# A change to a kernel

A Trainium2 kernel in raw Bass. Each change is traced through the code before it is run; then its result is given, and at the end why.

## The inputs

From the reference program:

~~~python
D_MODEL = 2048
BATCH = 1
SEQ = 256
DEPTH = 1
DIFF_HEADS = 8
DIFF_D = 64
NSA_HEADS = 8
NSA_KV = 2
NSA_GROUP = NSA_HEADS // NSA_KV
NSA_DK = 128
NSA_DV = 128
CMP_LEN = 32
CMP_STRIDE = 16
CMP_HIDDEN = 256
SLC_LEN = 64
SLC_TOPK = 16
WINDOW = 512
N_BUCKETS = 32
MAX_DISTANCE = 128
D_FF = 5632
CONV_W = 3
Q_BLOCK = 128
EPS = 1e-6
NEG = -1e30
FORCE = 1e30
TINY = 1e-30
DIFF_QK = DIFF_HEADS * 2 * DIFF_D
DIFF_V = DIFF_HEADS * 2 * DIFF_D
NSA_Q = NSA_HEADS * NSA_DK
NSA_K = NSA_KV * NSA_DK
NSA_V = NSA_KV * NSA_DV
N_GATES = NSA_HEADS * 3
SPLIT_SIZES = (DIFF_QK, DIFF_QK, DIFF_V, NSA_Q, NSA_K, NSA_V, NSA_K, NSA_V, NSA_K, NSA_V, N_GATES)
IN_COLS = 2 * DIFF_QK + DIFF_V + NSA_Q + 3 * (NSA_K + NSA_V) + N_GATES
MIX_WIDTH = DIFF_HEADS * 2 * DIFF_D + NSA_HEADS * NSA_DV
N_MIXERS = 2
N_A_LAYERS = (DEPTH + N_MIXERS - 1) // N_MIXERS
N_B_LAYERS = DEPTH // N_MIXERS
HGRN_EXPAND = 128
HGRN_HEADS = D_MODEL // HGRN_EXPAND
HGRN_KEY_DIM = HGRN_HEADS * HGRN_EXPAND
def setup_inputs(seed=0):
    out = dict(first_inputs(seed))
    for name, value in second_inputs(seed + 1).items():
        if name != "x":
            out[name + "_2"] = value
    return out
def setup_inputs(seed=0):
    import zlib
    import numpy as np
    out = dict(_drawn_inputs(seed))
    spreads = {}
    factors = {'lambda_q2': 51.384,
     'cmp_pos_k': 8.0,
     'conv_b': 5.499,
     'hgrn_gnorm_2': 16.437,
     'norm_pre_mix_2': 3.585,
     'norm_post_mix_2': 4.931,
     'norm_pre_ffn_2': 4.331,
     'norm_post_ffn_2': 23.139}
    for name, (base, spread) in spreads.items():
        noise = np.random.default_rng([zlib.crc32(name.encode()), seed]).standard_normal(out[name].shape)
        drawn = base * np.exp(spread * noise) if base else spread * noise
        out[name] = __import__('jax').numpy.asarray(drawn.astype(out[name].dtype))
    for name, factor in factors.items():
        out[name] = (out[name] * factor).astype(out[name].dtype)
    return out
~~~

## The kernel

This version passes the check below. Parts that the changes do not touch are left out, as marked.

~~~python
import math
from contextlib import ExitStack
import concourse.bass as bass
from concourse import mybir
ALU = mybir.AluOpType
ACT = mybir.ActivationFunctionType
F32 = mybir.dt.float32
F32R = mybir.dt.float32r
U8 = mybir.dt.uint8
AX = mybir.AxisListType
P = 128
S = 256
NT = S // P
D = 2048
KT = D // P
GC = 512
CK = 2
RING = 4
CPG = KT // CK
F = 5632
FT = F // P
DCH = FT // CK
NG = D // GC
FG = F // GC
EPS = 1e-6
NEG = -1e30
TINY = 1e-30
DIFF_H, NSA_H, NSA_KV = 8, 8, 2
NSA_GROUP = NSA_H // NSA_KV
DV, KC, VC, KS, VS, KW, VW = 2048, 4096, 4352, 4608, 4864, 5120, 5376
G0 = 5632
NGATE = 24
IN1 = G0 // GC
CMP_L, CMP_STRIDE, HID = 32, 16, 256
NC_ = (S - CMP_L) // CMP_STRIDE + 1
NCG = NSA_KV * NC_
CMP_LPC = CK * GC // HID
CMP_CH = CMP_L // CMP_LPC
LAM_INIT = 0.8 - 0.6 * math.exp(-0.3 * 0)
TOEP = 3 * P - 1
N_BUCKETS = 32
HPG = GC // P
HJ = D // GC
HGRP = 5
RC = ((0, 0), (1, 0), (0, 1), (1, 1))
SC = ((0, 0), (0, 1), (1, 1), (1, 0))
S_RAW = (0, 2, 3, None, None, 2, 3)
S_A = (0, 6, 1, 4, 3, 5, 2)
S_SGS = (2, 5, 9, 10)
SPLIT_IN_UP = (2, 5)
R_SGS = tuple(sg for sg in range(FG) if sg not in S_SGS)
DOWN_ORDER = (0, 1, 2, 3, 5, 4, 9, 6, 10, 7, 8)
# ... lines 53 to 60 stand in the diff
        self.n, self.i, self.sg, self.j, self.m, self.last = n, i, sg, j, m, last
        self.summed = sg in S_SGS
def down_steps():
    steps = []
    for i in range(NPAIR):
        for p, sg in enumerate(DOWN_ORDER):
            m0 = 4 * (i * FG + p)
            for j in range(7 if sg in S_SGS else 4):
                q = S_RAW[j] if sg in S_SGS else j
                steps.append(Step(len(steps), i, sg, j, None if q is None else m0 + q, p == FG - 1))
    return steps
DOWN = down_steps()
N_DOWN = len(DOWN)
M_DOWN = 4 * FG * NPAIR
SLOTS = 2 * RING
SLOT = [m % SLOTS if m < M_DOWN - SLOTS else m % RING for m in range(M_DOWN)]
TURN = [SLOT[:m].count(SLOT[m]) for m in range(M_DOWN)]
BEFORE = [max([k for k in range(m) if SLOT[k] == SLOT[m]], default=None) for m in range(M_DOWN)]
MAIN_TURNS, MORE_TURNS = SLOT.count(0), SLOT.count(RING)
LAST_MORE = max(d.n for d in DOWN if d.m is not None and SLOT[d.m] >= RING)
DOWN_FIRST_SUM = next(d.n for d in DOWN if d.summed)
assert DOWN_ORDER[0] in R_SGS and DOWN_ORDER[1] in R_SGS and DOWN_ORDER[-1] in R_SGS and DOWN_ORDER[-2] in R_SGS
assert DOWN_ORDER[-3] in S_SGS
FREED = {d.m: d.n for d in DOWN}
PAIR_END = [max(d.n for d in DOWN if d.i == i) + 1 for i in range(NPAIR)]
SUM_END = [max(d.n for d in DOWN if d.i == i and d.summed) + 1 for i in range(NPAIR)]
SUMS = {}
for d in DOWN:
    if d.summed and d.j == 0:
        SUMS[d.i, d.sg] = 4 * len(SUMS)
N_SUMS = 4 * len(SUMS)
SECOND = {d.m + 1: SUMS[d.i, d.sg] for d in DOWN if d.summed and d.j == 0}
SUM_AT = {d.n: d for d in DOWN if d.summed and d.j == 0}
T_KC, T_VC, T_DQ, T_DK, T_NQ, T_KS, T_KW = 0, 2, 4, 12, 20, 28, 30
def bass_two_blocks(nc, T):
    with ExitStack() as ctx:
        def sb(name, shape, dt=F32, where=ctx):
            return where.enter_context(nc.sbuf_tensor(name, shape, dt))
        made = {}
        def sem(name):
            if name not in made:
                made[name] = ctx.enter_context(nc.semaphore(name))
            return made[name]
        raw = sb("raw", [P, RING, CK * GC])
        whi = sb("whi", [P, RING, CK * GC], F32R)
        wlo = sb("wlo", [P, RING, CK * GC], F32R)
        with ExitStack() as r:
            x = sb("x", [P, NT, D], where=r)
        more = sb("more", [P, RING, CK * GC])
        ident = sb("ident", [P, P])
        gains = sb("gains", [P, 4, KT])
        taps = sb("taps", [P, 2, 4, 2 * FT])
        rstd = sb("rstd", [P, 4, NT])
        prs = sb("prs", [P, 4, NT])
        prime = sb("prime", [P, 1])
        uprow = sb("uprow", [P, S])
        upones = sb("upones", [P, P])
        psq = sb("psq", [P, 4, NT, NG])
        edge = sb("edge", [P, 1])
        sb("pad256", [P, 64])
        with ExitStack() as r:
            ybuf = sb("ybuf", [P, NT, D], where=r)
            hhi = sb("hhi", [P, 4 * len(R_SGS), S], F32R, r)
            hlo = sb("hlo", [P, 4 * len(R_SGS), S], F32R, r)
            parts = [sb(f"parts{j}", [P, 2, 14, P], F32R, r) for j in range(len(SPLIT_IN_UP))]
            h9 = sb("h9", [P, 4, S], where=r)
        hidden, psums = {9: h9}, {}
        for j, sg in enumerate(SPLIT_IN_UP):
            with ExitStack() as r:
                sb(f"hold_h{sg}", [P, NT * D + 8 * len(R_SGS) * S + j * 28 * P + 6 * P], where=r)
                hidden[sg] = sb(f"h{sg}", [P, 4, S], where=r)
                sb(f"hold_s{sg}", [P, 6 * P], where=r)
                psums[sg] = sb(f"psums{sg}", [P, 8, P], where=r)
        with ExitStack() as r:
            ut = [sb(f"ut{j}", [P, 4, S], where=r) for j in range(2)]
            cvg = sb("cvg", [P, 4, S], where=r)
            cvu = sb("cvu", [P, 4, S], where=r)
        with ExitStack() as r:
            sqj = sb("sqj", [P, D], where=r)
        with ExitStack() as r:
# ... lines 141 to 234 left out
        for name, chunks, groups in (("in1", IN1 * CPG + 2 * CMP_CH, IN1), ("out1", NG * CPG, NG),
                                     ("up1", 2 * FG * CPG, 2 * FG), ("down1", N_DOWN, NG),
                                     ("in2", HJ * HGRP * CPG, HJ * HGRP), ("out2", NG * CPG, NG),
                                     ("up2", 2 * FG * CPG, 2 * FG), ("down2", N_DOWN, NG)):
# ... lines 239 to 295 left out
        def s_load(sp, ph, i, per, c, src, kk=CK):
# ... lines 297 to 387 left out
        def back_load(sp, ph, w):
            for m in range(M_DOWN):
                i, p, q = m // (4 * FG), m // 4 % FG, m % 4
# ... lines 391 to 399 left out
                    sp.wait_ge(sem("sums"), ub[ph] + SECOND[BEFORE[m]] + 2)
# ... lines 401 to 569 left out
                act.wait_ge(sem("sums"), ub[ph] + SUMS[d.i, d.sg] + d.j - 2)
# ... lines 571 to 576 left out
            dve.tensor_tensor(wlo[:, d.n % RING, :], source7(d), whi[:, d.n % RING, :].bitcast(F32),
                              ALU.subtract).then_inc(lo_done, 1)
        def weight_sum(dve, ph, d, which):
            s0 = ub[ph] + SUMS[d.i, d.sg]
            b11, b12, b22, b21 = (down_slot(d.m + q) for q in range(4))
            if which == 1:
                down_landed(dve, ph, d.m)
                down_landed(dve, ph, d.m + 1)
                dve.tensor_tensor(SUM1, b11, b12, ALU.add).then_inc(sem("sums"), 1)
            if which == 3:
                down_landed(dve, ph, d.m + 2)
                dve.tensor_tensor(sum3(d), b12, b22, ALU.add).then_inc(sem("sums"), 1)
            if which == 2:
                dve.wait_ge(sem("sums"), s0 + 1)
                dve.tensor_tensor(b22, b22, SUM1, ALU.add).then_inc(sem("sums"), 1)
            if which == 4:
                dve.wait_ge(sem("sums"), s0 + 3)
                dve.tensor_tensor(b21, b21, b22, ALU.add).then_inc(sem("sums"), 1)
        def c1_act(act, ph, k, t, nxt):
            act.wait_ge(sem("pre_sums"), 4 * NPAIR * (DOWNS.index(ph) + 1))
            if t:
                act.wait_ge(chunk_used, cb[ph] + PAIR_END[NPAIR - 1] - 2)
            else:
                act.wait_ge(sem("down_c1"), DOWNS.index(ph) + 1)
            act.activation(P5B if t else P6B, cols(ph, 0)[:, t, :], ACT.Square, accum_out=psq[:, k, t, NG - 2:NG - 1])\
               .then_inc(sem("down_c1sq"), 1)
        def back_act(act, ph, k, nxt):
            for d in DOWN[TAIL_HI:]:
                down_hi(act, ph, d)
                for (n, sg), step in SEVEN_ACT.items():
                    if d.n == n:
                        seven_act(act, ph, sg, step)
                if d.n == SUM_END[d.i] - 3:
                    act.wait_ge(lo_done, cb[ph] + SUM_END[d.i] - 3)
                    act.activation(Q7, P1B, ACT.Copy).then_inc(sem("down_p1"), 1)
                if d.n in (PAIR_END[0] + 1, PAIR_END[0] + 3):
                    back_group_act(act, ph, k, 0, (d.n - PAIR_END[0]) // 2)
            end = cb[ph] + N_DOWN
            if nxt:
                s_hi(act, nxt, 0, 0, 0)
                c1_act(act, ph, k, 0, nxt)
                c1_act(act, ph, k, 1, nxt)
                s_hi(act, nxt, 0, 0, 1)
                last_act(act, ph, k, 0, end)
                s_hi(act, nxt, 0, 0, 2)
                last_act(act, ph, k, 1, end)
            else:
                c1_act(act, ph, k, 0, nxt)
                last_act(act, ph, k, 0, end)
                c1_act(act, ph, k, 1, nxt)
                last_act(act, ph, k, 1, end)
        def sums_c2(dve, ph, i):
            at = NPAIR * DOWNS.index(ph) + i + 1
            dve.wait_ge(sem("down_p1"), at)
            dve.wait_ge(chunk_used, cb[ph] + SUM_END[i] - 1)
            dve.tensor_tensor(U7, P6B, Q7, ALU.subtract).then_inc(sem("combined"), 1)
            dve.wait_ge(sem("combined"), 4 * at - 3)
            dve.tensor_tensor(W7, U7, P5B, ALU.subtract).then_inc(sem("combined"), 1)
            dve.wait_ge(sem("combined"), 4 * at - 2)
            dve.tensor_tensor(cols(ph, 1)[:, 0, :], cols(ph, 1)[:, 0, :], W7, ALU.add).then_inc(sem("pre_sums"), 1)
            dve.tensor_tensor(V7, W7, P7B, ALU.subtract).then_inc(sem("combined"), 1)
            dve.wait_ge(sem("combined"), 4 * at - 1)
            dve.tensor_tensor(cols(ph, 1)[:, 1, :], cols(ph, 1)[:, 1, :], V7, ALU.add).then_inc(sem("pre_sums"), 1)
        def sums_c1(dve, ph, i):
            at = NPAIR * DOWNS.index(ph) + i + 1
            dve.wait_ge(chunk_used, cb[ph] + SUM_END[i] + 2)
            dve.tensor_tensor(cols(ph, 0)[:, 0, :], cols(ph, 0)[:, 0, :], Q7, ALU.add).then_inc(sem("pre_sums"), 1)
            dve.tensor_tensor(M7, P7B, U7, ALU.subtract).then_inc(sem("combined"), 1)
            dve.wait_ge(sem("combined"), 4 * at - 0)
            dve.tensor_tensor(cols(ph, 0)[:, 1, :], cols(ph, 0)[:, 1, :], M7, ALU.add).then_inc(sem("pre_sums"), 1)
        def down_rest(dve, ph, k, t):
            dve.wait_ge(sem("down_c1sq"), NT * DOWNS.index(ph) + t + 1)
            dve.tensor_reduce(prs[:, k, t:t + 1], psq[:, k, t, 0:NG - 1], AX.X, ALU.add).then_inc(sem("rest"), 1)
            dve.wait_ge(sem("rest"), REST[ph] + 2 * t + 1)
            dve.tensor_scalar(prs[:, k, t:t + 1], prs[:, k, t:t + 1], 1.0 / D, EPS, ALU.mult, ALU.add)\
               .then_inc(sem("rest"), 1)
        def c1_y(dve, ph, t, gain_row):
            c = slice((NG - 2) * GC, (NG - 1) * GC)
            dve.wait_ge(sem("gain"), GAINS[ph, NPAIR - 1])
            dve.wait_ge(sem("down_c1sq"), NT * DOWNS.index(ph) + t + 1)
# ... lines 657 to 668 stand in the diff
                if d.n + 1 in SUM_AT:
                    weight_sum(dve, ph, SUM_AT[d.n + 1], 1)
                for back, which in ((0, 3), (1, 2), (2, 4)):
                    if d.n - back in SUM_AT:
                        weight_sum(dve, ph, SUM_AT[d.n - back], which)
                if d.n in (PAIR_END[0], PAIR_END[0] + 2):
                    back_group_dve(dve, ph, (d.n - PAIR_END[0]) // 2, gain_row)
                if d.n == SUM_END[d.i] + 1:
                    sums_c2(dve, ph, d.i)
                if d.n == SUM_END[d.i] + 4:
                    sums_c1(dve, ph, d.i)
            add = add_rows(dve, ph, k)
            if nxt:
                down_rest(dve, ph, k, 0)
                down_rest(dve, ph, k, 1)
                s_lo(dve, nxt, 0, 0, 0)
                c1_y(dve, ph, 0, gain_row)
                c1_y(dve, ph, 1, gain_row)
                unroot_dve(dve, ph, k, 0)
                add(0, 0)
                add(1, 0)
                s_lo(dve, nxt, 0, 0, 1)
                unroot_dve(dve, ph, k, 1)
                add(0, 1)
                last_y(dve, ph, k, 0, gain_row)
                add(1, 1)
                last_y(dve, ph, k, 1, gain_row)
            else:
                down_rest(dve, ph, k, 0)
                unroot_dve(dve, ph, k, 0)
                add(0, 0)
                add(1, 0)
                c1_y(dve, ph, 0, gain_row)
                last_y(dve, ph, k, 0, gain_row)
                down_rest(dve, ph, k, 1)
                add(2, 0)
                c1_y(dve, ph, 1, gain_row)
                add(3, 0)
                last_y(dve, ph, k, 1, gain_row)
                unroot_dve(dve, ph, k, 1)
                for q in range(NG):
                    add(q, 1)
        def add_rows(dve, ph, k):
            def add(q, t):
                c = slice(q * GC, (q + 1) * GC)
                if ph in ub:
                    dve.wait_ge(sem("x_back"), 16 * NT * (DOWNS.index(ph) + 1))
                if ph in ub and q >= NG - 2:
                    dve.wait_ge(group_free if t else sem(f"{ph}_y"), gb[ph] + NG if t else 6)
                elif q == NG - 1 and t == 0:
                    dve.wait_ge(sem(f"{ph}_y"), NT * (NG - 1) + 1)
                elif q == NG - 1 and t == 1:
                    dve.wait_ge(group_free, gb[ph] + NG)
                dve.scalar_tensor_tensor(out=x[:, t, c], in0=ybuf[:, t, c], scalar=prs[:, k, t:t + 1],
                                         in1=x[:, t, c], op0=ALU.mult, op1=ALU.add)\
                   .then_inc(sem(f"{ph}_x"), 1)
            return add
        def x_ready(ph):
            def wait(e, q, t=None):
                e.wait_ge(sem(f"{ph}_x"), 2 * q + 2 if t is None else 2 * t + q + 1)
            return wait
        BODY = 2 * CPG
        def up_load(sp, ph, w):
            def body(i):
                for c in range(BODY):
                    s_load(sp, ph, i, BODY, c, w_tile(w, CK * (c % CPG), i * GC + c // CPG * F))
            with sp.Fori(0, FG) as i:
                body(i)
        def up_pe(pe, ph, src_ready):
            def body(i, first):
                for c in range(BODY):
                    if c % CPG == 0 and not first:
                        group(pe, gb[ph] + c // CPG + i * 2)
                    if first:
                        lead_pe(pe, ph, c, x, src_ready)
                    if first and c == 0:
                        pe.wait_ge(group_free, gb[ph])
                    products_turned(pe, cb[ph] + c + i * BODY, c % RING, c // CPG, CK * (c % CPG),
                                    ph if first and c < CPG else None, sem(f"{ph}_row") if first and c == CPG else None)
                    if first and c == CPG - 1:
# ... lines 749 to 753 left out
            with pe.Fori(1, FG) as i:
                body(i, False)
        def up_act(act, ph, b, x_sem, x_count):
# ... lines 757 to 797 left out
            for i in range(FG):
                body(i, i == 0)
            for c in range(TAIL_HI):
                down_hi(act, DOWNS[b], DOWN[c])
                if c == 1:
                    nonlinear(FG - 1)
                if c == 3:
                    low_part(FG - 1, 1)
                if c == 4:
                    centre(FG - 1, 1)
        def up_dve(dve, ph, b, source):
# ... lines 809 to 836 left out
            def body(i, first):
                for c in range(LEAD if first else 0, BODY):
# ... lines 839 to 841 left out
                    if c == 7 and first:
                        sumsq_dve(dve, ph, 2 * b + 1)
                        dve.memset(edge[:, :], 0.0).then_inc(sem(f"{ph}_conv1"), 8)
# ... lines 845 to 862 left out
                    if i - 1 in SPLIT_IN_UP and c == 10:
                        seven_dve(dve, DOWNS[b], i - 1, 0)
                    if i - 2 in SPLIT_IN_UP and c == 0:
                        seven_dve(dve, DOWNS[b], i - 2, 1)
                    if i - 2 in SPLIT_IN_UP and c == 3:
                        seven_dve(dve, DOWNS[b], i - 2, 2)
            for i in range(FG):
                body(i, i == 0)
            for c in range(TAIL_LO):
                down_lo(dve, DOWNS[b], DOWN[c])
                if c == 3:
                    evacuate(FG - 1, 1)
                    scaled(FG - 1, 1)
                if c == 5:
                    convolve(FG - 1, 1)
        def up_pool(pool, ph, b, out_x):
            pool.memset(prime[:, :], 0.0).then_inc(sem(f"{ph}_hid"), 1)
            x_away(pool, b, out_x)
            for i in range(FG - 1):
                pool.wait_ge(sem(f"{ph}_nl"), i + 1)
                pool.wait_ge(sem(f"{ph}_conv1"), i * 8 + 16)
# ... lines 884 to 895 left out
        def last_hidden(dve, ph):
            up = f"up{ph[-1]}"
            dve.wait_ge(chunk_used, cb[ph])
            dve.wait_ge(sem(f"{up}_nl"), FG)
            dve.wait_ge(sem(f"{up}_conv1"), 8 * FG + 8)
            dve.tensor_tensor(hidden[FG - 1][:, :, :], cvg[:, :, :], cvu[:, :, :], ALU.mult)\
               .then_inc(sem(f"{up}_hid"), 1)
# ... lines 903 to 915 left out
        def seven_act(act, ph, i, step):
# ... lines 917 to 919 left out
            if step == 0:
                act.wait_ge(sem(f"up{ph[-1]}_hid"), i + 2)
# ... lines 922 to 929 left out
        def seven_dve(dve, ph, i, step):
            j = S_SGS.index(i) + len(S_SGS) * DOWNS.index(ph)
            to = parts[S_SGS.index(i)]
            h, sums, a11_a22, a21_a21, a11_a12 = seven_views(i)
            if step == 0:
                dve.wait_ge(sem(f"up{ph[-1]}_hid"), i + 2)
                if i not in SPLIT_IN_UP:
                    dve.wait_ge(chunk_used, cb[ph])
                dve.tensor_tensor(sums[:, 0:4, :].rearrange("p (b k) c -> p b k c", b=2), a11_a22, a21_a21, ALU.subtract)\
                    .then_inc(sem("seven_sum"), 1)
                dve.wait_ge(sem("seven_sum"), 4 * j + 1)
                dve.tensor_tensor(sums[:, 4:6, :], h[:, 0:2, 0:P], sums[:, 2:4, :], ALU.add).then_inc(sem("seven_sum"), 1)
                dve.wait_ge(sem("seven_sum"), 4 * j + 2)
                dve.tensor_tensor(sums[:, 6:8, :], h[:, 2:4, 0:P], sums[:, 4:6, :], ALU.subtract)\
                    .then_inc(sem("seven_sum"), 1)
            if step == 1:
                dve.wait_ge(sem("seven_hi"), 3 * j + 2)
                dve.tensor_tensor(to[:, 1, 0:4, :].rearrange("p (b k) c -> p b k c", b=2), a11_a12,
                                  to[:, 0, 0:4, :].bitcast(F32).rearrange("p (b k) c -> p b k c", b=2), ALU.subtract)
                dve.tensor_tensor(to[:, 1, 4:6, :], h[:, 2:4, P:S], to[:, 0, 4:6, :].bitcast(F32), ALU.subtract)\
                   .then_inc(sem("seven_sum"), 1)
            if step == 2:
                dve.wait_ge(sem("seven_hi"), 3 * j + 3)
                dve.tensor_tensor(to[:, 1, 6:14, :], sums[:, :, :], to[:, 0, 6:14, :].bitcast(F32), ALU.subtract)\
                    .then_inc(sem("seven_parts"), 1)
# ... lines 955 to 1989 left out
        def m2_dve(dve):
            def op(i, k):
                up, se = sem("m2_up"), sem("m2_se")
# ... lines 1993 to 2015 left out
                if what == 0:
# ... lines 2017 to 2022 left out
                    dve.tensor_tensor(ib1, ib1, pf2, ALU.mult).then_inc(up, 1)
# ... lines 2024 to 2031 left out
                if what == 2:
                    if s > 1:
                        dve.wait_ge(up, i * 7 + s - 1)
# ... lines 2035 to 2135 left out
        def gain_load(pool, ph, dst, name, half=None):
# ... lines 2137 to 2239 left out
~~~

## The check

Each version is built for the chip and then run in the instruction-level simulator with its race detector on. The run must end, and the outputs must be finite and agree with the reference within bounds. A version can fail by a data race, a semaphore race, a deadlock, NaN or inf, wrong values, a read of memory that it has not written, or a refusal by the build. The simulator fills memory that was never written with NaN and refuses most reads of bytes that still belong to an earlier tile. The race detector takes semaphore waits and drains, with what follows from them, as order. Queue order serves between TensorE's matmuls and transposes, except in the row-tile case below; on another engine it does not order a compute instruction's write after an earlier compute instruction's read, whatever the distance. It also counts as data races, when nothing orders them, two engines on one PSUM bank and 32-partition quadrant, reads included; two matmuls from different row tiles of one tiling mode into one bank and quadrant; and two Pool instructions in which different Q7 cores both read or both write the same 16 partitions, the cores being counted from each operand's start partition. A wait on an engine's compute instruction covers its earlier compute instructions. Most reads of SBUF or PSUM bytes last written under another tensor's name are refused, padding included.

## Change 1, to the kernel above

~~~diff
--- before.py
+++ after.py
@@ -53,8 +53,9 @@
 NPAIR = D // (2 * GC)
 DOWNS = ("down1", "down2")
 GAINS = {("out1", None): 16, ("down1", 0): 32, ("down1", 1): 48, ("out2", None): 64, ("down2", 0): 80, ("down2", 1): 96}
-SEVEN_ACT = {(10, 9): 0, (16, 9): 1, (27, 10): 0, (29, 10): 1}
-SEVEN_DVE = {(15, 9): 1, (17, 9): 2, (26, 10): 0, (28, 10): 1, (30, 10): 2}
+SEVEN_ACT = {(16, 9): 0, (27, 9): 1, (38, 10): 0, (40, 10): 1}
+SEVEN_DVE = {(16, 9): 0, (26, 9): 1, (28, 9): 2, (37, 10): 0, (39, 10): 1, (40, 10): 2}
+HIDDEN_DVE = 15
 REST = {"out1": 0, "down1": 2, "out2": 6, "down2": 8}
 class Step:
     def __init__(self, n, i, sg, j, m, last):
@@ -657,12 +658,13 @@
             m = dve.tensor_tensor(ybuf[:, t, c], cols(ph, 0)[:, t, :], gain_row[:, 0:GC], ALU.mult)
             m.then_inc(group_free if t else sem(f"{ph}_y"), 1)
         def back_dve(dve, ph, k, gain_row, nxt):
-            last_hidden(dve, ph)
-            seven_dve(dve, ph, 9, 0)
+            dve.wait_ge(sem(f"up{ph[-1]}_conv1"), 8 * FG + 8)
             if TAIL_LO in SUM_AT:
                 weight_sum(dve, ph, SUM_AT[TAIL_LO], 1)
             for d in DOWN[TAIL_LO:]:
                 down_lo(dve, ph, d)
+                if d.n == HIDDEN_DVE:
+                    last_hidden(dve, ph)
                 for (n, sg), step in SEVEN_DVE.items():
                     if d.n == n:
                         seven_dve(dve, ph, sg, step)
~~~

### Trace

1. The hunks, in order:
   - `SEVEN_ACT`, `SEVEN_DVE`: sg 9 and sg 10 preparation moves to later down steps, and sg 9's DVE step 0 enters the table at 16. Touches `hidden`, `psums`, `parts` and semaphores `seven_sum`, `seven_hi`, `seven_parts`.
   - `HIDDEN_DVE = 15` is new.
   - `back_dve`: `last_hidden` and `seven_dve(dve, ph, 9, 0)` leave the head, a wait on `conv1` at 96 stands there, and `last_hidden` runs after `down_lo` of step 15. Touches `cvg`, `cvu`, `hidden[10]`, `hid`.

2. Step numbers for pair 0 follow from `DOWN_ORDER`, with seven steps for sg 2, 5, 9, 10: sg0 0-3, sg1 4-7, sg2 8-14, sg3 15-18, sg5 19-25, sg4 26-29, sg9 30-36, sg6 37-40, sg10 41-47, sg7 48-51, sg8 52-55. Pair 1 runs 56-111. Keys 16 to 40 therefore occur once per phase, and `SUM_END[0]` is 48.

3. Is a key skipped because its loop starts too late? The old tables held ACT key 10 and DVE key 15, which the passing kernel had to reach, so `TAIL_HI` is at most 10 and `TAIL_LO` at most 15. `DOWN[TAIL_LO:]` contains 15; every new key fires.

4. Does sg 9 get ready before step 30? After lo 16, DVE step 0 waits `hid >= 11` and issues `seven_sum` increments 9, 10, 11 (j = 2). ACT step 0 follows hi 16 and waits only for `hid >= 11` in its printed lines. DVE step 1 after lo 26 waits `seven_hi >= 8`. ACT step 1 follows hi 27, and DVE step 2 after lo 28 waits `seven_hi >= 9`. Both precede chunk 30.

5. The same walk for sg 10 (j = 3): `last_hidden` after lo 15 brings `hid` to 12, so step 0 after lo 37 passes `hid >= 12` and makes `seven_sum` 13 to 15. ACT step 0 follows hi 38; DVE step 1 follows lo 39 and waits `seven_hi >= 11`. ACT step 1 follows hi 40, and DVE step 2 follows lo 40 with `seven_hi >= 12`. Parts are finished before chunk 41.

6. Can those waits form a cycle? At 40, DVE waits for ACT after hi 40. Hi 40 reuses ring slot 0, last held by chunk 36, whose lo DVE already issued; its parts were made at 28. At 28, DVE needs ACT after hi 27, which needs chunk 23 used. `weight_sum(…, 1)` for sg 10 stands after step 2 at 40, and ACT's first steps of sg 10 use raw tiles. No printed wait loops back.

7. Are semaphore counts still reached in order? `seven_sum` on DVE runs j=2 step 0 (three), step 1 (one), then j=3; the waits `4*j+1`, `4*j+2` fit. `hid` receives the Pool's memset and ten products before 11 is needed, and DVE's increment makes 12. That increment moved later, and on DVE it still comes ahead of the sg 9 wait.

8. What left the head with `last_hidden`: `chunk_used >= cb[ph]` and `nl >= FG`. Does DVE's work from `TAIL_LO` to 15 lose order? The retained `conv1 >= 96` covers the last `convolve(FG - 1, 1)`. DVE's `evacuate(FG - 1, 1)` lies before it, consuming the last up group. ACT issues `nonlinear(FG - 1)` at c == 1 and `centre(FG - 1, 1)` at c == 4. The bodies are left out, but a final convolution uses those results. The retained wait also covers DVE's own earlier reads of `ut`.

9. `cvg` and `cvu` now stay live until step 15, past the sg 2 sums at 8 to 10. Does `SUM1` or `sum3` overwrite them? Those definitions are left out. `sqj` overlays `ut0` and `ut1` (8 KiB), and two sum tiles of 4 KiB would fit there; the kept `conv1` wait suits that, but no printed line fixes the address.

10. Readers of `hidden[10]`: `seven_dve` step 0 waits `hid >= 12`, as does ACT; `last_hidden` increments `hid` on the product itself. `last_hidden` keeps its three waits. Q7's write comes at ACT step 45 after `lo_done`, beyond step 15 on DVE. Other users of the `cvg` bytes may be in left-out lines.

11. `psums` and `parts` of sg 9 and 10 are written later than before, still ahead of chunks 30 and 41, and pair 1 (sg 9 from 86) only rereads `parts`.

12. The printed lines show no failing step. The riskiest access is `last_hidden` reading `cvg`, `cvu` at 15 after sums began at 7 or 8; its operands' arrival is closed by `dve.wait_ge(sem(f"{up}_nl"), FG)` and the `conv1` wait, while a possible overlay stays unseen. The forecast is a pass.

Verdict before the run: it passes the check (chance of passing: 77 in 100).

### Result

The version passed the check. It also gave the right result on a Trainium2 chip.

## Why change 1 passed

A near version failed with a data race:

~~~text
RaceCondition: Single-core race (core 0)
WRITE(ybuf) without proper synchronization with prior op READ(ut1) which is DVE instruction #905, but this WRITE is only synchronized with DVE instructions through #904.
Prior Instruction I-18088 : DVE TensorScalarPtr wait:S[up1_conv1]>=92 out=[dt.float32@cvu_set+2:[[1024, 128], [1, 254]]] in=[dt.float32@ut1_set:[[1024, 128], [1, 254]], dt.float32@taps_set+84:[[704, 128], [1, 1]], dt.float32@cvu_set+2:[[1024, 128], [1, 254]]] op0=AluOpType.mult reverse0=False op1=AluOpType.add reverse1=False apply_transpose=False is_tensor_scalar_addr=False is_scalar_tensor_tensor=True is_tensor_tensor_scan=False negate_second_output=False  update:S[up1_conv1]++1
[cut]
~~~

From that version to this one:

~~~diff
--- before.py
+++ after.py
@@ -659,4 +659,5 @@
             m.then_inc(group_free if t else sem(f"{ph}_y"), 1)
         def back_dve(dve, ph, k, gain_row, nxt):
+            dve.wait_ge(sem(f"up{ph[-1]}_conv1"), 8 * FG + 8)
             if TAIL_LO in SUM_AT:
                 weight_sum(dve, ph, SUM_AT[TAIL_LO], 1)
~~~

Before the change, `last_hidden` at the head of `back_dve` waited on `conv1` at `8 * FG + 8`, that is 96, so everything DVE issued next followed the last convolution. The change moves that function to step 15 and keeps the wait at the head: `dve.wait_ge(sem(f"up{ph[-1]}_conv1"), 8 * FG + 8)`.

The near version differs only by lacking this line. Its message names a WRITE to `ybuf` against a READ of `ut1` by DVE instruction #905, a convolution op that increments `up1_conv1`; the write is covered only through #904. So the two names share bytes, and the write was left with no wait on that read. The writer's instruction is cut off; it is likely a DVE weight sum, since in the near version DVE still meets the wait at 96 in `last_hidden` at step 15, ahead of every evacuation that `back_dve` shows. The rule is the check's own statement: on an engine other than TensorE, queue order does not order a compute instruction's write after an earlier compute instruction's read. The wait at 96 restores the order, since a wait on an engine's compute instruction covers its earlier compute instructions.

The moved product still has its own waits in `last_hidden`, and its `hid` increment at step 15 precedes the `hid >= 12` waits for sg 10 after step 37 on DVE and 38 on ACT.

The trace in hindsight. The forecast was right. Step 8 decided it: it asked what order the head lost and named the retained `conv1` wait, and step 9 tied that wait to `ut` bytes being reused. Neither named `ybuf`, which the message shows as the written tensor, so the real hazard was met only in part. Step 9's overlay of `sqj` on `ut0` and `ut1` follows from the printed allocations, but placing the sum tiles there was a guess about left-out definitions; steps 8 and 10 also rested on left-out bodies. The pass settles the doubt whether the sums or other unseen writers overwrite `cvg` and `cvu` before step 15: no race or wrong value was reported. Step 8 is not borne out where it says that a final convolution uses the results of `nonlinear`: the convolution in the message reads only `ut1`, the taps and `cvu`, and it is `last_hidden` that waits for `nl`.

To carry over. When a function that begins with semaphore waits is moved later on its engine, check which instructions now run without those waits, including writes by the same engine to bytes that its earlier instructions read under another tensor's name.
